# A change to a kernel

A Trainium2 kernel in Tile. Each change is traced through the code before it is run; then its result is given, and at the end why.

## The inputs

From the reference program:

~~~python
D_MODEL = 1024
BATCH = 1
SEQ = 512
DEPTH = 1
GRID_W = 64
CTX_LEN = 256
DN_HEADS = 8
DN_HEAD_DIM = 128
DN_WIDTH = DN_HEADS * DN_HEAD_DIM
SHORT_CONV = 5
CHUNK = 64
POOL_GROUPS = 4
POOL_WINDOWS = (2, 4, 8, 16)
POOL_WIDTH = D_MODEL
POOL_GROUP_DIM = POOL_WIDTH // POOL_GROUPS
D_MIX = DN_WIDTH + POOL_WIDTH
PROJ_SIZES = (3 * DN_WIDTH, 4 * DN_HEADS, DN_WIDTH, POOL_WIDTH, POOL_WIDTH)
D_PROJ = sum(PROJ_SIZES)
PROJ_SPLITS = tuple(int(s) for s in np.cumsum(PROJ_SIZES)[:-1])
EPS = 1e-6
DEPTH_2 = 2
N_HEADS = 8
HEAD_DIM = 64
ATTN_WIDTH = N_HEADS * HEAD_DIM
CONV_CH = 512
CONV_K = 31
D_FF = 2816
D_PLE = 256
Q_BLOCK = 128
FFN_RES = 0.5
Q0 = 0
K0 = Q0 + ATTN_WIDTH
V0 = K0 + ATTN_WIDTH
F0 = V0 + ATTN_WIDTH
C0 = F0 + N_HEADS
GA0 = C0 + 2 * CONV_CH
GC0 = GA0 + D_MODEL
IN_COLS = GC0 + D_MODEL
_drawn_inputs = setup_inputs
def setup_inputs(seed=0):
    out = dict(first_inputs(seed))
    for name, value in second_inputs(seed + 1).items():
        if name != "x":
            out[name + "_2"] = value
    return out
def setup_inputs(seed=0):
    import zlib
    import numpy as np
    out = dict(_drawn_inputs(seed))
    spreads = {}
    factors = {'ctx': 3.077, 'c_ctx': 3.66, 'b_mod': 4.848, 'conv_b_2': 3.861, 'g_ple_2': 5.145}
    for name, (base, spread) in spreads.items():
        noise = np.random.default_rng([zlib.crc32(name.encode()), seed]).standard_normal(out[name].shape)
        drawn = base * np.exp(spread * noise) if base else spread * noise
        out[name] = __import__('jax').numpy.asarray(drawn.astype(out[name].dtype))
    for name, factor in factors.items():
        out[name] = (out[name] * factor).astype(out[name].dtype)
    return out
~~~

## The kernel

This version passes the check below. Parts that the changes do not touch are left out, as marked.

~~~python
import numpy as np
from contextlib import ExitStack
import concourse.bass as bass
import concourse.tile as tile
from concourse import mybir
F32 = mybir.dt.float32
F32R = mybir.dt.float32r
AF = mybir.ActivationFunctionType
ALU = mybir.AluOpType
PSUM = bass.MemoryType.PSUM
P = 128
S = 512
D = 1024
KD = D // P
# ... lines 15 to 17 left out
GRP = 8
UNIT = 4
# ... lines 20 to 72 left out
class Stream:
# ... lines 74 to 77 left out
        self.raw = {}
    def _load(self, u):
# ... lines 80 to 83 left out
        if g not in self.raw:
            self.raw = {g: self.pool.tile([P, GRP * P], F32, tag="wraw", name="wraw", bufs=3)}
# ... lines 86 to 91 left out
        hi = self.pool.tile([P, UNIT * P], F32R, tag="whi", name="whi", bufs=3)
        lo = self.pool.tile([P, UNIT * P], F32R, tag="wlo", name="wlo", bufs=3)
# ... lines 94 to 97 left out
    def get(self, key, n=1):
# ... lines 99 to 104 left out
        hi, lo = self.units[u]
# ... lines 106 to 112 left out
def make_consts(tc, kk, cpool):
    nc = tc.nc
    kk.ident = cpool.tile([P, P], F32, name="ident")
    nc.gpsimd.memset(kk.ident, 0.0)
    nc.gpsimd.affine_select(out=kk.ident, in_=kk.ident, compare_op=ALU.not_equal, fill=1.0, base=0,
                            pattern=[[-1, P]], channel_multiplier=1)
    kk.ones = {}
    for n in (1024, 512):
        t = cpool.tile([P, P], F32, name=f"ones{n}")
        nc.vector.memset(t, 1.0 / n)
        kk.ones[n] = t
    kk.epsb = cpool.tile([P, 1], F32, name="epsb")
    nc.vector.memset(kk.epsb, EPS)
    kk.identr = cpool.tile([P, P], F32R, name="identr")
    nc.vector.tensor_copy(kk.identr, kk.ident)
def mm3(nc, ps, w, x, start, stop):
    wh, wl = w
    xh, xl = x
    nc.tensor.matmul(ps, lhsT=wh, rhs=xh, start=start, stop=False)
    nc.tensor.matmul(ps, lhsT=wh, rhs=xl, start=False, stop=False)
    nc.tensor.matmul(ps, lhsT=wl, rhs=xh, start=False, stop=stop)
def split_scaled(nc, hi, lo, src, scale):
    nc.scalar.activation(hi, src, AF.Copy, scale=scale)
    nc.vector.scalar_tensor_tensor(lo, src, scale, hi.bitcast(F32), op0=ALU.mult, op1=ALU.subtract)
def split(nc, hi, lo, src):
    nc.scalar.copy(hi, src)
    nc.vector.tensor_tensor(lo, src, hi.bitcast(F32), op=ALU.subtract)
def par_col(par, po, name, l, m, j=0):
    o = po[name][0] + (l * po[name][1] + m) * po[name][2] + j
    return par[:, o:o + 1]
def block2(tc, kk, W, h, xp, x0, sq0, p_t, par, out_t):
    nc = tc.nc
    with ExitStack() as ctx:
        cp = ctx.enter_context(tc.tile_pool(name="b2c", bufs=1))
# ... lines 147 to 152 stand in the diff
        CV = ("gh8", "gl8", "gh9", "gl9", "gh10", "gl10", "cy0", "cy1")
        po = kk.paroff
        def pcol(name, l, m, j=0):
            return par_col(par, po, name, l, m, j)
        def tmp(name="t", shape=(P, S), dt=F32):
            return tp.tile(list(shape), dt, tag="t", name=name, bufs=NB)
        def psum(name):
            return acc.tile([P, S], F32, tag="acc", name=name)
        def paux(name, shape=(P, S)):
            return aux.tile(list(shape), F32, tag="aux", name=name)
        qk2 = [[[cp.tile([66, S], F32R, name=f"{n}2{b}{i}") for n in "qk"] for i in range(2)] for b in range(2)]
        ones2 = tmp("ones2")[64:66]
# ... lines 165 to 169 left out
        mt = tmp("mt", (P, P))
# ... lines 171 to 174 left out
        xh, xl = x0
        nx = [[None] * KD, [None] * KD]
        st = K()
        def mtile(i, name, dt=F32R):
            return mp.tile([P, S], dt, tag=f"m{i}", name=name)
        def prep(m, gname, l, alt=False):
            if alt:
                nx[0][m], nx[1][m] = mtile(2 * m, f"nh{m}"), mtile(2 * m + 1, f"nl{m}")
            else:
                nx[0][m] = xp.tile([P, S], F32R, tag=f"xh{m}", name=f"xh{m}")
# ... lines 185 to 189 left out
        def sumsq(m):
# ... lines 191 to 193 left out
            else:
                t = tmp("sqm")
                nc.scalar.activation(t, h[m], AF.Square)
                nc.vector.tensor_tensor(st.sq, st.sq, t, op=ALU.add)
        def rstd(dst, ps, rows=P):
            s = tmp("rs")[:, :dst.shape[-1]]
            nc.scalar.activation(s, ps, AF.Sqrt, bias=kk.epsb)
# ... lines 201 to 204 left out
        def norm(sq=None, n=1024):
            sq = st.sq if sq is None else sq
            ps = paux("ssps")
            nc.tensor.matmul(ps, lhsT=kk.ones[n], rhs=sq, start=True, stop=True)
            R = cp.tile([P, S], F32, tag="R", name="R", bufs=2)
            rstd(R, ps)
            return R
        def proj(name, l, col, ps=None, k_n=KD, x=None):
            ps = psum("pj") if ps is None else ps
            x = (xh, xl) if x is None else x
# ... lines 215 to 218 left out
        def proj_steps(ps, name, l, col):
            for k in range(KD):
                mm3(nc, ps, W.get((name, l, k * P, col)), (xh[k], xl[k]), k == 0, k == KD - 1)
                yield
        def token_sums(sq):
            ps = paux("ts", (P, 8))
            for t in range(4):
                nc.tensor.matmul(ps[:, 2 * t:2 * t + 2], lhsT=sq[:, t * P:t * P + P], rhs=kk.ones[1024][:, 0:2],
# ... lines 227 to 233 stand in the diff
            nc.vector.tensor_tensor(s, v, s, op=ALU.mult)
            nc.vector.scalar_tensor_tensor(r, s, 1.5, r, op0=ALU.add, op1=ALU.mult)
        def spread(r):
            ps = paux("spread")
            for t in range(4):
                nc.tensor.matmul(ps[:, t * P:t * P + P], lhsT=r[:, t:t + 1].to_broadcast([P, P]), rhs=kk.ident,
# ... lines 240 to 247 stand in the diff
            nc.vector.tensor_tensor(v[1], v[1], r[0], op=ALU.mult)
            nc.vector.tensor_tensor(v[1], v[1], r[0], op=ALU.mult)
            nc.vector.tensor_scalar(v[1], v[1], EPS, None, op0=ALU.add)
            token_rstd(r[1], v[1])
            nc.vector.tensor_tensor(r[1], r[1], r[0], op=ALU.mult)
            R = cp.tile([P, S], F32, tag="R", name="R", bufs=2)
            nc.scalar.copy(R, spread(r[1]))
            def scale_h():
                Rh = tmp("Rh")
                nc.scalar.copy(Rh, spread(r[0]))
                for m in range(KD):
                    nc.vector.tensor_tensor(h[m], h[m], Rh, op=ALU.mult)
            return R, scale_h
        def ffn(l, wi, wo, after, first=False):
            if first:
                R, scale_h = first_norm()
            else:
                R = norm()
            for half in range(2):
                gh, gl = [], []
                for jj in range(HALF):
# ... lines 269 to 271 left out
                    a = tmp("fa")
                    nc.vector.tensor_tensor(a, pa, R, op=ALU.mult)
                    nc.scalar.activation(a, a, AF.Silu)
                    b = tmp("fb")
                    nc.vector.tensor_tensor(b, pb, R, op=ALU.mult)
# ... lines 277 to 294 left out
        def mixer(l, after):
            R = norm()
# ... lines 297 to 338 left out
            def conv_steps():
                for cb in range(4):
# ... lines 341 to 344 left out
                    for j in range(29, -1, -1):
                        s = 30 - j
                        nc.vector.scalar_tensor_tensor(yy[:, s:], ca[cb][:, :S - s], pcol("conv_w", l, cb, j),
                                                       yy[:, s:], op0=ALU.mult, op1=ALU.add)
                        yield
                    y.append(yy)
# ... lines 351 to 359 left out
            def heads(hp, qk1, filler):
                rr = [slice(64 * i, 64 * i + 64) for i in range(2)]
                def fill(n):
                    for _ in range(n):
                        next(filler, None)
                pp = [[], []]
                for qb in range(4):
# ... lines 367 to 373 left out
                        nc.tensor.matmul(ps[:, :n], lhsT=q[:, qs], rhs=k[:, :n], start=False, stop=False)
                    fill(FILL[qb])
# ... lines 376 to 382 stand in the diff
                        nc.vector.reciprocal(sm[:, 2:3], sm[:, 1:2])
                        if ENG2["pe"] == "a":
                            nc.scalar.activation(pe, pe, AF.Copy, scale=sm[:, 2:3])
                        else:
                            nc.vector.tensor_scalar(pe, pe, sm[:, 2:3], None, op0=ALU.mult)
                        pp[i].append(pe)
                    taps(TAPS1[qb])
                po_ = paux("o")
                for kb in range(4):
                    n = S - kb * P
                    pts = []
                    for i in range(2):
                        ps = paux("pt")
                        for qb in range(kb, 4):
                            nc.tensor.transpose(ps[:, (qb - kb) * P:(qb - kb) * P + P], pp[i][qb][:, kb * P:kb * P + P],
                                                kk.ident)
                        t = mtile(8 + kb % 2 * 4 + 2 * i, "pt", F32)[:, :n]
                        copy = nc.scalar.copy if ENG2["pt"][i] == "a" else nc.vector.tensor_copy
                        copy(t, ps[:, :n])
                        pts.append(t)
                    fill(FILL[4 + kb])
                    for i, r in enumerate(rr):
# ... lines 405 to 409 left out
                taps(TAPS0)
            pst = paux("sst", (P, 8))
# ... lines 412 to 418 stand in the diff
                wh, wl = W.get(("w_in_2", l, k * P, 1024), 4)
                for t in range(4):
                    ts = slice(t * P, t * P + P)
                    nc.tensor.matmul(vps[t], lhsT=xh[k][:, ts], rhs=wh, start=k == 0, stop=False)
                    nc.tensor.matmul(vps[t], lhsT=xl[k][:, ts], rhs=wh, start=False, stop=False)
                    nc.tensor.matmul(vps[t], lhsT=xh[k][:, ts], rhs=wl, start=False, stop=k == KD - 1)
            vt = [mtile(t, f"vt{t}", F32) for t in range(4)]
            for t in range(4):
                nc.scalar.activation(vt[t], vps[t], AF.Copy, scale=Rt[:, 2 * t:2 * t + 1])
            taps(TAPSV)
            pf = proj("f_2", l, 0)
            z = tmp("z")[0:72]
            nc.vector.tensor_tensor(z, pf[0:72], R[0:72], op=ALU.mult)
            bf = par[0:72, po["b_f"][0] + l:po["b_f"][0] + l + 1]
            nc.vector.tensor_scalar(z, z, bf, None, op0=ALU.add)
            e = tmp("e")[0:72]
            nc.scalar.activation(e, z, AF.Abs)
            nc.scalar.activation(e, e, AF.Exp, scale=-1.0)
            nc.scalar.activation(e, e, AF.Ln, bias=1.0)
            nc.vector.scalar_tensor_tensor(e, z, 0.0, e, op0=ALU.min, op1=ALU.subtract, reverse1=True)
            c = tmp("c")[0:72]
            nc.vector.tensor_tensor_scan(c, e, e, 0.0, op0=ALU.add, op1=ALU.max)
            cs.append(cp.tile([72, S], F32R, tag="cs", name="cs"))
            nc.scalar.copy(cs[0], c)
            nc.vector.tensor_tensor(cs[0][64:72], c[64:72], cs[0][64:72].bitcast(F32), op=ALU.subtract)
            gates = []
            def gate_steps(i):
                pg = psum("pj")
                yield from proj_steps(pg, "w_in_2", l, 2568 + i * P)
                g = tmp("ga")
                nc.vector.tensor_tensor(g, pg, R, op=ALU.mult)
# ... lines 450 to 469 left out
            def conv_out():
                taps(200)
                sq = tmp("ysq")
# ... lines 473 to 513 left out
        def ple(l, after):
            R = norm()
            pr = [gp.tile([P, S], F32, tag=f"gh{8 + k}", name="pr") for k in range(2)]
            ph, pl = [], []
            for k in range(2):
                nc.sync.dma_start(pr[k], p_t[l, k * P:k * P + P, :])
                a, b = gt(k, "h", "ph"), gt(k, "l", "pl")
                split(nc, a, b, pr[k])
                ph.append(a)
                pl.append(b)
            gates = []
            for i in range(KD + 1):
                if i < KD:
                    pg = proj("w_ple_gate_2", l, i * P)
                    g = tmp("pg")
                    nc.vector.tensor_tensor(g, pg, R, op=ALU.mult)
                    nc.scalar.activation(g, g, AF.Sigmoid)
                    gates.append(g)
# ... lines 532 to 538 left out
        for l in range(2):
            ffn(l, "w_ff1_in_2", "w_ff1_out_2", lambda m: prep(m, "g_mix", l), first=l == 0)
            mixer(l, lambda m: prep(m, "g_ff2", l))
            ffn(l, "w_ff2_in_2", "w_ff2_out_2", lambda m: prep(m, "g_ple", l))
            if l == 0:
# ... lines 544 to 551 stand in the diff
        for m in range(KD):
            t = tmp("fin")
            nc.vector.scalar_tensor_tensor(t, h[m], pcol("g_final", 0, m), R, op0=ALU.mult, op1=ALU.mult)
# ... lines 555 to 559 left out
def par_block2(a):
    cols, off, at = [], {}, 0
    def add(name, arr, nb, nj):
        nonlocal at
        cols.append(arr)
        off[name] = (at, nb, nj)
        at += arr.shape[1]
# ... lines 567 to 584 left out
NX = 512
NCX = 256
NT = NX + NCX
# ... lines 588 to 591 left out
PAIRS = [[2 * i, 2 * i + 1, 2 * i + 8, 2 * i + 9] for i in range(4)]
# ... lines 593 to 597 left out
def order1():
# ... lines 599 to 603 left out
    def mod(bs):
# ... lines 605 to 647 left out
def par_block1(a):
    cols, off, at = [], {}, 0
    def add(name, arr):
        nonlocal at
        cols.append(np.asarray(arr, np.float32))
        off[name] = at
        at += arr.shape[1]
    add("gain", blocks(a["norm_gain"], 8))
    add("b_mod", blocks(a["b_mod"], 24))
# ... lines 657 to 663 left out
    add("a_log", np.broadcast_to(np.asarray(a["a_log"]).reshape(1, 16), (P, 16)))
# ... lines 665 to 672 left out
    return out.reshape(4, 512)
def block1(tc, kk, W, h, xp, hp, xt, ctxt, par1, po, rcnt, prep2):
    nc = tc.nc
# ... lines 676 to 686 stand in the diff
        def tmp(name="t", shape=(P, S), dt=F32):
            return tp.tile(list(shape), dt, tag="t", name=name, bufs=5)
        def scaled(key, dst, src, scale=None):
# ... lines 690 to 694 left out
            elif scale is None:
                nc.scalar.copy(dst, src)
# ... lines 697 to 700 left out
        def pchn(name):
            return chn.tile([P, S], F32, tag="chn", name=name)
        def pmis(name):
            return mis.tile([P, S], F32, tag="mis", name=name)
        def triangle(dst, op, fill, pattern, base=0, cm=1, init=0.0):
            nc.gpsimd.memset(dst, init)
            nc.gpsimd.affine_select(out=dst, in_=dst, compare_op=op, fill=fill, base=base,
                                    pattern=pattern, channel_multiplier=cm)
        cons = {}
        for d in range(2):
            t = tmp("tri", (P, P))
            triangle(t, ALU.is_ge, 0.0, [[1, P] if d == 0 else [-1, P]], cm=-1 if d == 0 else 1, init=1.0)
            cons["tri", d] = t
            m = tmp("m", (P, P))
            triangle(m, ALU.is_ge, NEG, [[1, P] if d == 0 else [-1, P]], cm=-1 if d == 0 else 1)
# ... lines 716 to 718 left out
        for b in (16, 32, 64):
# ... lines 720 to 723 left out
            for t in range(2):
                lo = b if t == 0 else 0
                nc.gpsimd.affine_select(out=mv[:, :, t], in_=mv[:, :, t], compare_op=ALU.is_ge, fill=0.0, base=-lo,
                                        pattern=[[-2 * b, g], [0, b]], channel_multiplier=1)
                nc.gpsimd.affine_select(out=mv[:, :, t], in_=mv[:, :, t], compare_op=ALU.is_ge, fill=0.0, base=lo + b - 1,
                                        pattern=[[2 * b, g], [0, b]], channel_multiplier=-1)
# ... lines 730 to 736 stand in the diff
            nc.gpsimd.affine_select(out=zt, in_=zt, compare_op=ALU.not_equal, fill=1.0, base=base,
                                    pattern=[[-1, 16]], channel_multiplier=1)
        nc.vector.tensor_copy(zs, zt)
        DD = []
        for i in range(1):
            lt = cp.tile([112, 16, 16], F32, name=f"Lt{i}")
            nc.gpsimd.memset(lt, 0.0)
            xx = cp.tile([112, 16, 16], F32, name=f"Xx{i}")
            nc.gpsimd.memset(xx, 0.0)
# ... lines 746 to 774 stand in the diff
            for m in range(KD):
                t = cp.tile([P, NX], F32, tag=f"o{m}", name=f"raw{m}")
                nc.sync.dma_start(t, xt[m * P:m * P + P, :])
                raw[0].append(t)
        def load_ctx():
            for tag, m, n in (("E", 0, 3), ("E", 3, 3), ("B", 6, 2)):
                t = cp.tile([P, 3, NCX], F32, tag=tag, name=f"rawc{m}", bufs=2)
                nc.sync.dma_start(t[:, :n], ctxt[m * P:(m + n) * P, :].rearrange("(m p) n -> p m n", p=P))
                raw[1].extend(t[:, j] for j in range(n))
        def load_mod(i):
            for c in MODW[i]:
                if c == "w":
                    t = W.pool.tile([P, 8 * P], F32, tag="wraw", name="mw", bufs=3)
                else:
                    t = cp.tile([P, 8 * P if c == "K" else 12 * P], F32, tag="QK" if c == "K" else c, name="mw", bufs=2)[:, :8 * P]
                W.group(len(mods), t)
                mods.append(t)
        def newton(r, v, s):
            nc.vector.scalar_tensor_tensor(s, r, -0.5, r, op0=ALU.mult, op1=ALU.mult)
            nc.vector.tensor_tensor(s, v, s, op=ALU.mult)
# ... lines 795 to 845 stand in the diff
                early.extend((pacc("px"), (pchn if j else pacc)("pc")[:, :NCX]) for j in range(len(EARLY)))
            for k in range(2 * i, 2 * i + 2):
                for (name, col), (px, pc) in zip(EARLY, early):
                    w = W.get((name, 0, k * P, col))
# ... lines 850 to 862 stand in the diff
        load_mod(3)
        modulated(1)
# ... lines 865 to 871 left out
        def project(col, with_ctx, name="w_in"):
            px = pacc("px")
            pc = pacc("pc")[:, :NCX] if with_ctx else None
            for k in range(KD):
                w = W.get((name, 0, k * P, col))
                if with_ctx:
                    mm3(nc, pc, w, (ch_[k], cl_[k]), k == 0, k == KD - 1)
                mm3(nc, px, w, (xh[k], xl[k]), k == 0, k == KD - 1)
            return px, pc
        def chunk(tc_, tx_, c):
            return tc_[:, c * P:c * P + P] if c < 2 else tx_[:, c * P - NCX:c * P - NCX + P]
        px, pc = early[0]
        abc, abx = tmp("abc")[0:32, :NCX], tmp("abx")[0:32]
        nc.scalar.copy(abc, pc[0:32])
        nc.scalar.copy(abx, px[0:32])
        pt = pmis("abN")
        for c in range(6):
# ... lines 889 to 899 stand in the diff
        nc.scalar.activation(e, e, AF.Exp, scale=-1.0)
        nc.scalar.activation(e, e, AF.Ln, bias=1.0)
        nc.vector.scalar_tensor_tensor(e, z, 0.0, e, op0=ALU.max, op1=ALU.add)
        nc.vector.scalar_tensor_tensor(g_, e, -1.0, ea.unsqueeze(1).to_broadcast([P, 6, 16]), op0=ALU.mult, op1=ALU.mult)
        pg = pmis("G")
# ... lines 905 to 912 left out
        nc.scalar.activation(eG, G, AF.Exp)
        nc.vector.tensor_scalar(negeG, eG, -1.0, None, op0=ALU.mult)
        nc.vector.tensor_tensor(etail, gl, G, op=ALU.subtract)
        nc.scalar.activation(etail, etail, AF.Exp)
# ... lines 917 to 923 stand in the diff
        GT = cp.tile([80, NT], F32R, name="GT")
        for a, b in ((0, 2), (2, 6)):
            pt = pmis("GT")
            for c in range(a, b):
                nc.tensor.transpose(pt[0:80, (c - a) * P:(c - a) * P + P], G2[:, c, :], kk.ident)
# ... lines 929 to 935 stand in the diff
        turn = [0]
        def conv5(px, pc, blk, dst):
# ... lines 938 to 942 left out
            lo = 2 if pc is not None else NCX + 4
            n = NT + 6 - 2 - lo
# ... lines 945 to 951 stand in the diff
                nc.vector.scalar_tensor_tensor(t, u[:, lo + j - 2:lo + j - 2 + n], w[j], t, op0=ALU.mult, op1=ALU.add)
            if dst is None:
                for o, k in ((2, NCX), (NCX + 4, NX)):
                    nc.scalar.activation(u[:, o:o + k], t[:, o - 2:o - 2 + k], AF.Silu)
                return u[:, 2:NT + 4]
# ... lines 957 to 960 left out
        def k_in(hd):
# ... lines 962 to 966 left out
            for a, b in ((0, 2), (2, 6)):
                pt = pmis("kNp")
# ... lines 969 to 975 stand in the diff
                    nc.scalar.activation(junk[:, :P], st.kN[:, c], AF.Square, accum_out=ss[:, 0, c:c + 1])
                else:
                    nc.vector.scalar_tensor_tensor(junk[:, :P], st.kN[:, c], 1.0, st.kN[:, c], op0=ALU.mult, op1=ALU.mult,
                                                   accum_out=ss[:, 0, c:c + 1])
            nc.vector.tensor_scalar(ss[:, 0], ss[:, 0], EPS, None, op0=ALU.add)
            nc.scalar.activation(ss[:, 1], ss[:, 0], AF.Sqrt)
            nc.vector.reciprocal(ss[:, 2], ss[:, 1])
            nc.vector.tensor_tensor(ss[:, 3], ss[:, 0], ss[:, 2], op=ALU.mult)
# ... lines 984 to 990 stand in the diff
            st.rn = ss[:, 1]
            return st
        def v_in(st):
# ... lines 994 to 997 left out
            for a, b in ((0, 2), (2, 6)):
                pt = pmis("vNp")
                for c in range(a, b):
                    nc.tensor.transpose(pt[:, (c - a) * P:(c - a) * P + P], vT[:, tok(c)], kk.ident)
                for c in range(a, b):
                    scaled("vN", st.v[:, c], pt[:, (c - a) * P:(c - a) * P + P], st.rn[:, c:c + 1])
        def q_in(st):
            hd = st.hd
            px, _ = project(hd * P, False)
            st.qT = cp.tile([P, NX], F32, tag="qT", name="qT", bufs=2)
            conv5(px, None, hd, st.qT)
            qs = tmp("qsq")
            nc.scalar.activation(qs, st.qT, AF.Square)
# ... lines 1011 to 1017 stand in the diff
            kc = [st.kT[:, tok(c)] for c in range(6)]
            st.E = E = []
            for d in range(2):
                r = 8 * d + hd
                e = cp.tile([P, 6, P], F32, tag="E", name="E", bufs=2)
                E.append(e)
                for a, b in ((0, 2), (2, 6)):
                    n = (b - a) * P
                    ps = pmis("Ep")
                    nc.tensor.matmul(ps[:, :n], lhsT=zs[:, r:r + 1].to_broadcast([80, P]), rhs=GT[:, a * P:b * P],
                                     start=True, stop=False)
                    nc.tensor.matmul(ps[:, :n].rearrange("p (c r) -> p c r", r=P), lhsT=kk.identr,
                                     rhs=cons["maskr", d].unsqueeze(1).to_broadcast([P, b - a, P]), start=False, stop=True)
                    for c in range(a, b):
                        nc.scalar.activation(e[:, c], ps[:, (c - a) * P:(c - a) * P + P], AF.Exp, bias=negG[:, c, r:r + 1])
            st.B = cp.tile([P, 6, P], F32, tag="B", name="B", bufs=2)
            for c in range(6):
                scaled("B", st.B[:, c], E[1][:, c], st.ga[:, 0, c, 1:2])
            for c in range(6):
                nc.vector.scalar_tensor_tensor(st.B[:, c], E[0][:, c], st.ga[:, 0, c, 0:1], st.B[:, c], op0=ALU.mult, op1=ALU.add)
            for a, b in ((0, 2), (2, 6)):
                ps = pmis("KK")
# ... lines 1040 to 1047 left out
            lr = tmp("lr")[0:48, :256].rearrange("p (r c) -> p r c", c=16)
            nc.sync.dma_start(lr, db.rearrange("m b r c -> (m b) r c"))
# ... lines 1050 to 1057 left out
            st.P = cp.tile([P, 6, 2, P], F32, tag="P", name="Pm", bufs=2)
            st.Q = cp.tile([P, 6, 2, P], F32, tag="Q", name="Qm", bufs=2)
# ... lines 1060 to 1106 left out
        def chains(st):
# ... lines 1108 to 1111 left out
            SS = [cp.tile([P, P], F32, tag=f"S{d}", name="S", bufs=1) for d in range(2)]
            order = ((0, 1, 2, 3, 4, 5), (1, 0, 5, 4, 3, 2))
            seen = set()
            for i in range(6):
                for d in range(2):
# ... lines 1117 to 1121 left out
                    ps = pchn("chn")
                    pa, py = ps[:, 0:P], ps[:, P:2 * P]
                    if i > 0:
                        nc.tensor.matmul(pa, lhsT=kc[c], rhs=Sd, start=True, stop=True)
                        if isx:
                            po2 = pchn("po")
                            pb, po_ = po2[:, 0:P], po2[:, P:2 * P]
                            nc.tensor.matmul(pb, lhsT=st.qT[:, x * P:x * P + P], rhs=Sd, start=True, stop=True)
                        rhs = tp.tile([P, P], F32, tag="rhs", name="rhs", bufs=2)
# ... lines 1131 to 1134 left out
                    if i < 5:
                        y2 = tp.tile([P, P], F32, tag="y2", name="y2", bufs=2)
                        scaled("y2", y2, py, st.ga[:, 1, c, d:d + 1])
# ... lines 1138 to 1142 left out
                    if isx:
                        y1 = tp.tile([P, P], F32, tag="y1", name="y1", bufs=2)
                        scaled("y1", y1, py, st.ga[:, 0, c, d:d + 1])
# ... lines 1146 to 1148 left out
                            scaled("O", O[:, x], pb, eG[:, c, r:r + 1])
                            seen.add(c)
                        nc.tensor.matmul(po_, lhsT=st.QK[:, d, x], rhs=y1, start=True, stop=True)
# ... lines 1152 to 1158 stand in the diff
            nc.vector.scalar_tensor_tensor(f[:, 0], f[:, 0], 1.0 / P, st.sq, op0=ALU.mult, op1=ALU.add)
            nc.scalar.activation(f[:, 1], f[:, 0], AF.Sqrt)
            nc.vector.reciprocal(f[:, 2], f[:, 1])
            newton(f[:, 2], f[:, 0], f[:, 3])
            ps = pmis("oTp")
            for x in range(4):
                scaled("fs", st.O[:, x], st.O[:, x], f[:, 2, x:x + 1])
                nc.tensor.transpose(ps[:, x * P:x * P + P], st.O[:, x], kk.ident)
            nc.vector.scalar_tensor_tensor(z, ps, pcol("dn_gain"), z, op0=ALU.mult, op1=ALU.mult)
            oT.append(z)
        def zproj(hd):
            px, _ = project(3104 + hd * P, False)
# ... lines 1171 to 1194 left out
                        finish(prev, zd)
            prev = st
        for m in range(KD):
# ... lines 1198 to 1209 stand in the diff
        dsp = ((dt[:, 0], dt[:, 1]), (dt[:, 2], yl2[:, 0]))
        yt = cp.tile([P, 3, S], F32R, tag="Q", name="ysp", bufs=2)
        yp = ((yt[:, 0], yt[:, 1]), (yt[:, 2], yl2[:, 1]))
        boxes = [t.rearrange("p (r c) -> p r c", c=64) for t in (qt[:, 1024:], cp.tile([P, S], F32, tag="qT", name="box", bufs=2))]
        zps = [cp.tile([P, 6, P], F32, tag=t, name="zp", bufs=2).rearrange("p c r -> p (c r)")[:, :S] for t in ("kN", "vN")]
        for t in ups:
            nc.gpsimd.memset(t, 0.0)
        nc.gpsimd.memset(rows, 0.0)
        def pool_in(g):
            w = POOLS[g]
            rc = tmp("rcn")
            nc.sync.dma_start(rc, rcnt[g:g + 1, :].to_broadcast([P, S]))
            for e in range(2):
                px, _ = project(4128 + (2 * g + e) * P, False)
                up = ups[e]
                scaled("up", up[:, :, 8:72], px.rearrange("p (r c) -> p r c", c=64))
                cur, lo, hi_, k = up, 8 - w // 2, 72 + w // 2 - 1, 1
                while k < w:
                    s1, s2 = (1, 0) if k == 1 else (k // 2, k // 2)
                    lo, hi_ = lo + s1, hi_ - s2
                    nxt = cns[0] if cur is not cns[0] else cns[1]
                    dst = nxt[:, :, lo:hi_] if 2 * k < w else rows[:, 4:12]
                    if 2 * k == w:
                        lo, hi_ = 8, 72
                    nc.vector.tensor_tensor(dst, cur[:, :, lo - s1:hi_ - s1], cur[:, :, lo + s2:hi_ + s2], op=ALU.add)
                    cur, k = nxt, 2 * k
                box = boxes[e]
                if w == 16:
                    v4 = rns[0]
# ... lines 1239 to 1242 left out
                else:
                    cur, off, lo, hi_, k = rows, 4, -(w // 2), 8 + w // 2 - 1, 1
                    while k < w:
                        s1, s2 = (1, 0) if k == 1 else (k // 2, k // 2)
                        lo, hi_ = lo + s1, hi_ - s2
                        last = 2 * k == w
                        nxt = box if last else rns[0] if cur is not rns[0] else rns[1]
                        if last:
                            lo, hi_ = 0, 8
# ... lines 1252 to 1259 left out
        def pool_mid(g):
            for e in range(2):
                px, _ = project(5152 + (2 * g + e) * P, False)
# ... lines 1263 to 1295 left out
        slots = []
# ... lines 1297 to 1319 left out
def tile_main(tc, xt, ctxt, w1, w2, p1, p2, rcnt, pt, out_t, off1, off2):
    nc = tc.nc
    with ExitStack() as ctx:
        cp = ctx.enter_context(tc.tile_pool(name="cp", bufs=1))
        wp = ctx.enter_context(tc.tile_pool(name="wp", bufs=1))
        hp = ctx.enter_context(tc.tile_pool(name="hp", bufs=1))
        xp = ctx.enter_context(tc.tile_pool(name="xp", bufs=1))
        kk = K()
        kk.sqp = cp
        kk.paroff = off2
        make_consts(tc, kk, cp)
        par = cp.tile([P, p2.shape[1]], F32, name="par2")
# ... lines 1332 to 1360 left out
def kernel(**inputs):
# ... lines 1362 to 1366 left out
    for name, a in arrays.items():
        feed[f"in_{name}_dram"] = a
        args.append(nc.dram_tensor(f"in_{name}_dram", a.shape, mybir.dt.from_np(a.dtype), kind="ExternalInput").ap())
    args.append(nc.dram_tensor("out_0_dram", (D, S), F32, kind="ExternalOutput").ap())
# ... lines 1371 to 1375 left out
~~~

## The check

Each version is built for the chip and then run in the instruction-level simulator with its race detector on. The run must end, and the outputs must be finite and agree with the reference within bounds. A version can fail by a data race, a semaphore race, a deadlock, NaN or inf, wrong values, a read of memory that it has not written, or a refusal by the build. The simulator fills memory that was never written with NaN and refuses most reads of bytes that still belong to an earlier tile. Tile gives a tile its slot at its first write; tiles of one tag take their slots in the order in which the code first writes them, while other ready work may be reordered; a deadlock over slots is found when the kernel is built.

## Change 1, to the kernel above

~~~diff
--- before.py
+++ after.py
@@ -147,6 +147,7 @@
         mp = ctx.enter_context(tc.tile_pool(name="b2m", bufs=1))
         gp = ctx.enter_context(tc.tile_pool(name="b2g", bufs=1))
         tp = ctx.enter_context(tc.tile_pool(name="b2t", bufs=1))
+        sp = ctx.enter_context(tc.tile_pool(name="b2s", bufs=1))
         acc = ctx.enter_context(tc.tile_pool(name="b2a", bufs=BANKS2[0], space=PSUM))
         aux = ctx.enter_context(tc.tile_pool(name="b2u", bufs=BANKS2[1], space=PSUM))
         NB = 6
@@ -227,7 +228,7 @@
                                  start=True, stop=True)
             return ps[:, ::2]
         def token_rstd(r, v):
-            s = cp.tile([P, 4], F32, tag="ts", name="ts", bufs=2)
+            s = sp.tile([P, 4], F32, tag="ts", name="ts", bufs=2)
             nc.scalar.activation(s, v, AF.Sqrt)
             nc.vector.reciprocal(r, s)
             nc.vector.scalar_tensor_tensor(s, r, -0.5, r, op0=ALU.mult, op1=ALU.mult)
@@ -240,8 +241,8 @@
                                  start=True, stop=True)
             return ps
         def first_norm():
-            v = [cp.tile([P, 4], F32, name=f"fv{i}") for i in range(2)]
-            r = [cp.tile([P, 4], F32, name=f"fr{i}") for i in range(2)]
+            v = [sp.tile([P, 4], F32, name=f"fv{i}") for i in range(2)]
+            r = [sp.tile([P, 4], F32, name=f"fr{i}") for i in range(2)]
             for i in range(2):
                 nc.vector.tensor_scalar(v[i], token_sums(sq0[i]), EPS if i == 0 else 0.0, None, op0=ALU.add)
             token_rstd(r[0], v[0])
@@ -376,7 +377,7 @@
                     for i, ps in enumerate(pss):
                         o = ps[:, :n]
                         nc.tensor.matmul(ps[:, qs], lhsT=kk.identr, rhs=maskr, start=False, stop=True)
-                        sm = cp.tile([P, 4], F32, tag="sm", name="sm", bufs=4)
+                        sm = sp.tile([P, 4], F32, tag="sm", name="sm", bufs=4)
                         nc.vector.tensor_reduce(sm[:, 0:1], o, axis=mybir.AxisListType.X, op=ALU.max, negate=True)
                         pe = cp.tile([P, n], F32, tag=f"pe{qb}", name="pe", bufs=2)
                         nc.scalar.activation(pe, o, AF.Exp, bias=sm[:, 0:1], accum_out=sm[:, 1:2])
@@ -412,7 +413,7 @@
             for t in range(4):
                 nc.tensor.matmul(pst[:, 2 * t:2 * t + 2], lhsT=st.sq[:, t * P:t * P + P],
                                  rhs=kk.ones[1024][:, 0:2], start=True, stop=True)
-            Rt = cp.tile([P, 8], F32, tag="Rt", name="Rt")
+            Rt = sp.tile([P, 8], F32, tag="Rt", name="Rt")
             rstd(Rt, pst)
             vps = [psum(f"v{t}") for t in range(4)]
             for k in range(KD):
@@ -544,8 +545,8 @@
                 ple(l, lambda m: prep(m, "g_ff1", 1, alt=True))
             else:
                 ple(l, lambda m: sumsq(m))
-        v = cp.tile([P, 4], F32, name="lv")
-        r = cp.tile([P, 4], F32, name="lr")
+        v = sp.tile([P, 4], F32, name="lv")
+        r = sp.tile([P, 4], F32, name="lr")
         nc.vector.tensor_scalar(v, token_sums(st.sq), EPS, None, op0=ALU.add)
         token_rstd(r, v)
         R = spread(r)
@@ -676,11 +677,12 @@
     with ExitStack() as ctx:
         cp = ctx.enter_context(tc.tile_pool(name="b1c", bufs=1))
         tp = ctx.enter_context(tc.tile_pool(name="b1t", bufs=1))
+        sp = ctx.enter_context(tc.tile_pool(name="b1o", bufs=1))
         dp = ctx.enter_context(tc.tile_pool(name="b1d", bufs=2, space=bass.MemoryType.DRAM))
         acc = ctx.enter_context(tc.tile_pool(name="b1a", bufs=BANKS[0], space=PSUM))
         mis = ctx.enter_context(tc.tile_pool(name="b1m", bufs=BANKS[1], space=PSUM))
         chn = ctx.enter_context(tc.tile_pool(name="b1s", bufs=BANKS[2], space=PSUM))
-        par = cp.tile([P, par1.shape[1]], F32, name="par1")
+        par = sp.tile([P, par1.shape[1]], F32, name="par1")
         nc.sync.dma_start(par, par1)
         def pcol(name, i=0, n=1):
             return par[:, po[name] + i:po[name] + i + n]
@@ -730,7 +732,7 @@
             cons["mk", b] = mk
         onesm = cp.tile([P, P], F32, name="onesm")
         nc.vector.memset(onesm, 1.0)
-        zs = cp.tile([80, 16], F32R, name="zsel")
+        zs = sp.tile([80, 16], F32R, name="zsel")
         zt = tmp("zt", (80, 16))
         nc.gpsimd.memset(zt, 0.0)
         for base in (0, -64):
@@ -746,29 +748,32 @@
             nc.gpsimd.affine_select(out=xx, in_=xx, compare_op=ALU.not_equal, fill=1.0, base=0,
                                     pattern=[[1, 16], [-1, 16]], channel_multiplier=0)
             DD.append((lt, xx))
-        cm = cp.tile([P, 2 * KD + 30], F32, name="cm")
+        cm = sp.tile([P, 2 * KD + 30], F32, name="cm")
         nc.vector.memset(cm, 0.0)
         for i, nme in enumerate(("c", "cc")):
             nc.scalar.activation(cm[:, i:2 * KD:2], pcol(nme, 0, 8), AF.Silu)
-        sum4 = cp.tile([P, 2], F32, name="sum4")
+        ea = sp.tile([P, 16], F32, name="ea")
+        nc.scalar.activation(ea, pcol("a_log", 0, 16), AF.Exp)
+        warm = sp.tile([P, 1], F32, name="warm")
+        nc.scalar.activation(warm, kk.epsb, AF.Sqrt)
+        sum4 = sp.tile([P, 2], F32, name="sum4")
         nc.gpsimd.memset(sum4, 0.0)
         for base in range(0, -P, -32):
             nc.gpsimd.affine_select(out=sum4, in_=sum4, compare_op=ALU.not_equal, fill=1.0, base=base,
                                     pattern=[[-1, 2]], channel_multiplier=1)
-        modv = cp.tile([P, 24, 2], F32, name="modv")
+        modv = sp.tile([P, 24, 2], F32, name="modv")
         def modulation(bs, ps, tiles):
             for k in range(KD):
                 o = k % 4 * 32
                 nc.tensor.matmul(ps[o:o + 32], lhsT=cm[:, 2 * k:2 * k + 32], rhs=tiles(k), start=k < 4, stop=k >= 4)
             row = tmp("mrow")
-            with tc.high_priority():
-                nc.scalar.copy(row, ps)
-                pm = pmis("modT")
-                for j in range(4):
-                    nc.tensor.matmul(pm[:, 2 * j:2 * j + 2], lhsT=row[:, j * P:j * P + P], rhs=sum4, start=True, stop=True)
-                for j in (0, 2):
-                    nc.vector.tensor_tensor(modv[:, bs[j]:bs[j] + 2], pm[:, 2 * j:2 * j + 4].rearrange("p (a b) -> p a b", b=2),
-                                            pcol("b_mod", bs[j], 2).unsqueeze(2).to_broadcast([P, 2, 2]), op=ALU.add)
+            nc.scalar.copy(row, ps)
+            pm = pmis("modT")
+            for j in range(4):
+                nc.tensor.matmul(pm[:, 2 * j:2 * j + 2], lhsT=row[:, j * P:j * P + P], rhs=sum4, start=True, stop=True)
+            for j in (0, 2):
+                nc.vector.tensor_tensor(modv[:, bs[j]:bs[j] + 2], pm[:, 2 * j:2 * j + 4].rearrange("p (a b) -> p a b", b=2),
+                                        pcol("b_mod", bs[j], 2).unsqueeze(2).to_broadcast([P, 2, 2]), op=ALU.add)
         raw = [[], []]
         mods = []
         def load_x():
@@ -795,51 +800,51 @@
             nc.vector.scalar_tensor_tensor(r, s, 1.5, r, op0=ALU.add, op1=ALU.mult)
         def squares(i):
             R, n = raw[i], (NX, NCX)[i]
-            sq = cp.tile([P, NT + 6], F32, tag=f"u{n // NX}", name="sq")[:, :n]
+            nt = n // P
+            sq = sp.tile([P, NT + 6], F32, tag=f"u{n // NX}", name="sq")[:, :n]
             nc.scalar.activation(sq, R[0], AF.Square)
             for m in range(1, KD):
                 t = tmp("sqm")[:, :n]
                 nc.scalar.activation(t, R[m], AF.Square)
                 nc.vector.tensor_tensor(sq, sq, t, op=ALU.add)
-            return sq
-        def rms(i, sq):
-            n = (NX, NCX)[i]
-            nt = n // P
             ps = pmis("ss")[:, :2 * nt]
             for c in range(nt):
                 nc.tensor.matmul(ps[:, 2 * c:2 * c + 2], lhsT=sq[:, c * P:c * P + P], rhs=kk.ones[1024][:, 0:2], start=True, stop=True)
-            v, s, r = (tmp("r3")[:, :nt] for _ in range(3))
+            return ps
+        def rms(i, ps):
+            nt = (NX, NCX)[i] // P
+            v, s, r = (sp.tile([P, 4], F32, name="r3")[:, :nt] for _ in range(3))
             nc.vector.tensor_scalar(v, ps[:, ::2], EPS, None, op0=ALU.add)
             nc.scalar.activation(s, v, AF.Sqrt)
             nc.vector.reciprocal(r, s)
             newton(r, v, s)
-            pr = pmis("rr")[:, :n]
+            pr = pchn("rr")[:, :nt * P]
             for c in range(nt):
                 nc.tensor.matmul(pr[:, c * P:c * P + P], lhsT=r[:, c:c + 1].to_broadcast([P, P]), rhs=kk.ident, start=True, stop=True)
-            R = cp.tile([P, NT + 6], F32, tag=f"u{2 + i}", name="rms")[:, :n]
-            nc.scalar.copy(R, pr)
-            return R
-        A = cp.tile([P, KD, 2], F32, name="A")
+            return pr
+        A = sp.tile([P, KD, 2], F32, name="A")
         xh, xl, ch_, cl_ = [], [], [], []
         def modulated(i):
             a = slice(2 * i, 2 * i + 2)
             nc.vector.scalar_tensor_tensor(A[:, a], modv[:, KD + 2 * i:KD + 2 * i + 2], 1.0,
                                            pcol("gain", 2 * i, 2).unsqueeze(2).to_broadcast([P, 2, 2]), op0=ALU.add, op1=ALU.mult)
-            for m in range(2 * i, 2 * i + 2):
-                a = xp.tile([P, S], F32R, tag=f"xh{m}", name=f"xh{m}")
-                b = xp.tile([P, S], F32R, tag=f"xl{m}", name=f"xl{m}")
-                xh.append(a)
-                xl.append(b)
+            ms = range(2 * i, 2 * i + 2)
+            for m in ms:
+                xh.append(xp.tile([P, S], F32R, tag=f"xh{m}", name=f"xh{m}"))
+                xl.append(xp.tile([P, S], F32R, tag=f"xl{m}", name=f"xl{m}"))
                 c = hp.tile([P, S], F32R, tag=f"h{m}", name=f"cx{m}")
                 ch_.append(c[:, :NCX])
                 cl_.append(c[:, NCX:])
-                for j, hi, lo in ((0, a, b), (1, ch_[m], cl_[m])):
-                    t, sh = raw[j][m], modv[:, m, j:j + 1]
+            for j, his, los in ((0, xh, xl), (1, ch_, cl_)):
+                for m in ms:
+                    t = raw[j][m]
                     nc.vector.scalar_tensor_tensor(t, t, A[:, m, j:j + 1], Rm[j], op0=ALU.mult, op1=ALU.mult)
-                    nc.scalar.activation(hi, t, AF.Identity, bias=sh)
-                    nc.vector.scalar_tensor_tensor(lo, t, sh, hi.bitcast(F32), op0=ALU.add, op1=ALU.subtract)
+                    nc.scalar.activation(his[m], t, AF.Identity, bias=modv[:, m, j:j + 1])
+                for m in ms:
+                    nc.vector.scalar_tensor_tensor(los[m], raw[j][m], modv[:, m, j:j + 1], his[m].bitcast(F32),
+                                                   op0=ALU.add, op1=ALU.subtract)
         def first_modulation(i):
-            modulation(PAIRS[i], pchn("mod"), lambda k: mods[4 * i + k // 2][:, k % 2 * 4 * P:(k % 2 + 1) * 4 * P])
+            modulation(PAIRS[i], pmis("mod"), lambda k: mods[4 * i + k // 2][:, k % 2 * 4 * P:(k % 2 + 1) * 4 * P])
         early = []
         def early_steps(i):
             if not early:
@@ -850,13 +855,13 @@
                     mm3(nc, px, w, (xh[k], xl[k]), k == 0, k == KD - 1)
                     mm3(nc, pc, w, (ch_[k], cl_[k]), k == 0, k == KD - 1)
         W.i = 16 * GRP
-        load_mod(0)
         load_x()
         load_ctx()
-        load_mod(1)
-        load_mod(2)
+        for i in range(3):
+            load_mod(i)
+        ss = [squares(i) for i in range(2)]
+        Rm = [rms(i, ss[i]) for i in range(2)]
         first_modulation(0)
-        Rm = [rms(i, squares(i)) for i in range(2)]
         modulated(0)
         first_modulation(1)
         early_steps(0)
@@ -889,11 +894,9 @@
             nc.tensor.transpose(pt[:, c * 32:c * 32 + 32], chunk(abc, abx, c), kk.ident[0:32, 0:32])
         ptv = pt[:, 0:192].rearrange("p (c r) -> p c r", r=32)
         def gcol(name):
-            return cp.tile([P, 6, 16], F32, name=name)
+            return sp.tile([P, 6, 16], F32, name=name)
         z, e, g_ = (tmp(n)[:, :96].rearrange("p (c r) -> p c r", r=16) for n in ("gz", "ge", "gg"))
         beta = gcol("beta")
-        ea = cp.tile([P, 16], F32, name="ea")
-        nc.scalar.activation(ea, pcol("a_log", 0, 16), AF.Exp)
         nc.vector.tensor_tensor(z, ptv[:, :, 0:16], pcol("dt_bias", 0, 16).unsqueeze(1).to_broadcast([P, 6, 16]), op=ALU.add)
         nc.scalar.activation(beta, ptv[:, :, 16:32], AF.Sigmoid)
         nc.scalar.activation(e, z, AF.Abs)
@@ -917,7 +920,7 @@
         nc.scalar.activation(egl, gl, AF.Exp)
         G2 = tmp("G2")[:, :480].rearrange("p (c r) -> p c r", r=80)
         nc.vector.memset(G2, 0.0)
-        Gr = cp.tile([P, 6, 16], F32R, name="Gr")
+        Gr = sp.tile([P, 6, 16], F32R, name="Gr")
         nc.vector.tensor_copy(Gr, G)
         nc.vector.tensor_copy(G2[:, :, 0:16], Gr.bitcast(F32))
         nc.vector.tensor_tensor(G2[:, :, 64:80], G, Gr.bitcast(F32), op=ALU.subtract)
@@ -929,7 +932,7 @@
             nc.vector.tensor_copy(GT[:, a * P:b * P], pt[0:80, :(b - a) * P])
         us = {}
         for i in range(4):
-            u = cp.tile([P, NT + 6], F32, tag=f"u{i}", name=f"u{i}")
+            u = sp.tile([P, NT + 6], F32, tag=f"u{i}", name=f"u{i}")
             for o in (0, NCX + 2, NT + 4):
                 nc.gpsimd.memset(u[:, o:o + 2], 0.0)
             us[i] = u
@@ -945,7 +948,7 @@
             if pc is not None:
                 scaled("uc", u[:, 2:2 + NCX], pc)
             scaled("ux", u[:, NCX + 4:NT + 4], px)
-            t = tp.tile([P, NT + 2], F32, tag="cv", name="cv", bufs=1)[:, :n]
+            t = sp.tile([P, NT + 2], F32, tag="cv", name="cv", bufs=1)[:, :n]
             w = [pcol("conv_w", blk * 5 + j) for j in range(5)]
             nc.scalar.activation(t, u[:, lo:lo + n], AF.Copy, scale=w[2])
             for j in (0, 1, 3, 4):
@@ -969,7 +972,7 @@
                 for c in range(a, b):
                     nc.tensor.transpose(pt[:, (c - a) * P:(c - a) * P + P], st.kT[:, tok(c)], kk.ident)
                 scaled("kN", st.kN[:, a:b], pt[:, :(b - a) * P].rearrange("p (c r) -> p c r", r=P))
-            ss = cp.tile([P, 4, 6], F32, tag="ssk", name="ssk", bufs=2)
+            ss = sp.tile([P, 4, 6], F32, tag="ssk", name="ssk", bufs=2)
             junk = tmp("junk")
             for c in range(6):
                 if ENG["sq"] == "a":
@@ -984,7 +987,7 @@
             nc.vector.tensor_tensor(ss[:, 3], ss[:, 3], ss[:, 1], op=ALU.add)
             nc.vector.tensor_scalar(ss[:, 1], ss[:, 3], 0.5, None, op0=ALU.mult)
             nc.vector.reciprocal(ss[:, 2], ss[:, 0])
-            st.ga = cp.tile([P, 2, 6, 2], F32, tag="ga", name="ga", bufs=2)
+            st.ga = sp.tile([P, 2, 6, 2], F32, tag="ga", name="ga", bufs=2)
             rec = ss[:, 2].unsqueeze(2).to_broadcast([P, 6, 2])
             nc.vector.tensor_tensor(st.ga[:, 0], beta[:, :, hd::8], rec, op=ALU.mult)
             nc.vector.tensor_tensor(st.ga[:, 1], st.ga[:, 0], etail[:, :, hd::8], op=ALU.mult)
@@ -1011,7 +1014,7 @@
             pq = pmis("ssq")
             for c in range(4):
                 nc.tensor.matmul(pq[:, 2 * c:2 * c + 2], lhsT=qs[:, c * P:c * P + P], rhs=onesm[:, 0:2], start=True, stop=True)
-            st.sq = cp.tile([P, 4], F32, tag="ssq", name="ssq", bufs=2)
+            st.sq = sp.tile([P, 4], F32, tag="ssq", name="ssq", bufs=2)
             nc.vector.tensor_scalar(st.sq, pq[:, 0:8:2], EPS, P * EPS, op0=ALU.add, op1=ALU.mult)
         def pre(st):
             hd = st.hd
@@ -1152,7 +1155,7 @@
                         nc.vector.tensor_tensor(O[:, x], O[:, x], po_, op=ALU.add)
         oT = []
         def finish(st, z):
-            f = cp.tile([P, 4, 4], F32, tag="f", name="f", bufs=2)
+            f = sp.tile([P, 4, 4], F32, tag="f", name="f", bufs=2)
             junk = tmp("junk2")
             for x in range(4):
                 nc.scalar.activation(junk[:, x * P:x * P + P], st.O[:, x], AF.Square, accum_out=f[:, 0, x:x + 1])
@@ -1198,12 +1201,12 @@
             t = hp.tile([P, S], F32, tag=f"h{m}", name=f"h{m}")
             nc.sync.dma_start(t, xt[m * P:m * P + P, :])
             h.append(t)
-        ups = [cp.tile([P, NT + 6], F32, tag=f"u{2 + e}", name="up")[:, :640].rearrange("p (r c) -> p r c", c=80) for e in range(2)]
+        ups = [sp.tile([P, NT + 6], F32, tag=f"u{2 + e}", name="up")[:, :640].rearrange("p (r c) -> p r c", c=80) for e in range(2)]
         cns = [cp.tile([P, 6, P], F32, tag="E", name="cn", bufs=2).rearrange("p c r -> p (c r)")[:, :640].rearrange("p (r c) -> p r c", c=80)
                for _ in range(2)]
         qt = cp.tile([P, 1536], F32, tag="Q", name="rows", bufs=2)
         rows = qt[:, :1024].rearrange("p (r c) -> p r c", c=64)
-        rns = [tp.tile([P, 14, 64], F32, tag="cv", name="rn0", bufs=1),
+        rns = [sp.tile([P, 14, 64], F32, tag="cv", name="rn0", bufs=1),
                cp.tile([P, 14, 64], F32, tag="B", name="rn1", bufs=2)]
         yl2 = cp.tile([P, 2, S], F32R, tag="QK", name="yl2", bufs=2)
         dt = cp.tile([P, 3, S], F32R, tag="P", name="dsp", bufs=2)
~~~

### Trace

1. The diff, in order.
 - block2 opens an SBUF pool `sp` ("b2s", bufs=1). Tiles `ts`, `fv{i}`, `fr{i}`, `sm`, `Rt`, `lv`, `lr` move into it with unchanged shapes, tags and bufs.
 - block1 opens `sp` ("b1o", bufs=1). `par1`, `zsel`, `cm`, `sum4`, `modv`, `A`, the `gcol` tiles, `Gr`, the `u{i}` tags, `cv`, `ssk`, `ga`, `ssq`, `f` move there.
 - `ea` and its Exp move to the front, and a `warm` Sqrt is added.
 - `modulation` loses `tc.high_priority()`.
 - `squares` now also does the token-sum matmuls and returns PSUM (`mis`). `rms` takes that PSUM, allocates v, s, r as `sp.tile([P, 4], F32, name="r3")`, puts the broadcast in `pchn("rr")` instead of `pmis`, and returns the PSUM tile without a copy.
 - `modulated` is split into passes over j and m.
 - `first_modulation` uses `pmis("mod")` instead of `pchn`.
 - Load order becomes x, ctx, mod 0 to 2; squares and rms precede the first modulation.
 - `ups` and `rns[0]` follow their tags into `sp`.

2. block2 moves. `sm` keeps `tag="sm"` and `bufs=4`, and `ts` keeps `bufs=2`. `fv0`, `fv1`, `fr0`, `fr1`, `lv`, `lr` have six different names. Are two live tiles put in one slot here? No: each untagged tile has its own name, and the tagged ones keep their counts. `Rt` has one buffer, as before. Closed.

3. block1 tags that must stay in one pool. `u{n // NX}` in `squares` gives u1 for n=512 and u0 for n=256. `us[i]` and `ups` (u2, u3) are also in `sp` now, and `cv` in `conv5` and `rns[0]` both moved. No moved tag is left partly in `cp` in the printed lines. The bytes for u0 to u3 (774·4 = 3096 each) move rather than grow. Added growth is `warm` and the r3 tiles, a few bytes before padding. The total cannot be formed from the printed lines.

4. `ea` and `warm`. `ea` reads `pcol("a_log", 0, 16)`, part of `par`, which `nc.sync.dma_start(par, par1)` writes before. Its later reader is the `g_` line, and it is untagged with a unique name. `warm` reads `kk.epsb`, set in `make_consts`. It is never read, which leaves no unwritten read. Both are ScalarE activations on SBUF. Closed.

5. `modulation` without priority. The row copy, four matmuls and two adds are the same instructions with the same operands. The `high_priority` block printed no semaphore, so no wait goes with it. Only scheduling changes.

6. `modulated`. For i=0, m=0,1 are appended to `xh`, `xl`, `ch_`, `cl_` before `his[m]` and `los[m]` are indexed. For i=3, m=6,7 index lists of length 8. Each `raw[j][m]` is scaled in place, then read by the Identity and by the lo pass, both after it in code order. `Rm[j]` is now a PSUM operand of `scalar_tensor_tensor`, with `t` and `A` in SBUF. The Trainium skill's PSUM page allows VectorE one tensor input from PSUM, so the operand is legal.

7. PSUM banks. `ss[0]` and `ss[1]` sit in `mis`, each read once by the first `tensor_scalar` in `rms`, then free for `mod` and `modT`. `rr` for i=0 and i=1 hold two `chn` banks until `modulated(3)`. `early_steps` takes `pchn` for j=1 and up. Does that leave a slot? The bank counts are in `BANKS`, which stands in a left-out line, so this stays open and carries no weight.

8. Load order. ctx takes two E slots and one B slot before the mod tiles. Whether a `MODW` entry names E or B is left out. No finding from it.

9. `rms` scratch. Before, `tmp("r3")` used `tag="t"` with `bufs=5`, so v, s, r took three of five slots. Now:
 `v, s, r = (sp.tile([P, 4], F32, name="r3")[:, :nt] for _ in range(3))`
 No tag and no bufs are given, the pool has bufs=1, and all three tiles carry one name. Does each get its own slot? An untagged tile takes its name as its tag: tiles of one tag share `bufs` slots, and the default is the name. The passing code fits that reading: `t = cpool.tile([P, P], F32, name=f"ones{n}")` runs twice from one variable in a bufs=1 pool, with both tiles kept in `kk.ones`, and only the names differ. `fv{i}`, `fr{i}` and the four-index `qk2` names follow the same habit. So three tiles of tag "r3" share one slot.

10. Running `rms(0, ss[0])`, nt=4, one slot:
 - `tensor_scalar(v, ps[:, ::2], ...)` is the first write of v, and v takes the slot.
 - `nc.scalar.activation(s, v, AF.Sqrt)` is the first write of s. It needs the slot, which is free only after every accessor of v is done.
 - Accessors of v include this activation itself, which reads v, and `nc.vector.tensor_tensor(s, v, s, op=ALU.mult)` in `newton`.
 - That `newton` line needs s, which needs the slot that v holds. The activation also waits for a release that depends on itself.
 The cycle is closed inside two lines. Reordering other ready work cannot break it, since no other instruction frees the slot. r is a third tile with the same need, live to the `pr` matmuls.

11. Could the three tiles escape by v being finished early? No: v is read by the very instruction that first writes s, so it cannot be released before s has a slot. `rms(1, ss[1])`, nt=2, would add three more tiles to the same slot and never gets there.

12. Weighing. Every operand tested in steps 2 to 6 is legal and written before it is read. Steps 7 and 8 rest on left-out constants. Step 10 is certain on every schedule: one slot, three tiles live together. A deadlock over slots is found when the kernel is built, so it is met before any value is computed. The forecast is a deadlock at build, in `rms`, on the slot of "r3".

Verdict before the run: it deadlocks (chance of passing: 5 in 100).

### Result

The version deadlocked.

~~~text
DeadlockException: Deadlock detected!
Tile up_5828 (needed by I-5841, InstMemset from kernel.py::1219) is waiting for a slot of tag 'u2' of pool 'b1o' (bufs=1); all of that tag's slots are held by u2_658.
Tile up_5829 (needed by I-5842, InstMemset from kernel.py::1219) is waiting for a slot of tag 'u3' of pool 'b1o' (bufs=1); all of that tag's slots are held by u3_662.
Tile r3_286 (needed by I-289, InstActivation from kernel.py::818) is waiting for a slot of tag 'r3' (without tag= or offset=, a tile's tag is its name) of pool 'b1o' (bufs=1); all of that tag's slots are held by r3_285.
Tile Qm_2010 (needed by I-2026, InstMemset from kernel.py::1067) is waiting for a slot of tag 'Q' of pool 'b1c' (bufs=2); all of that tag's slots are held by Qm_1318, Qm_801.
Tile Pm_2009 (needed by I-2014, InstMemset from kernel.py::1067) is waiting for a slot of tag 'P' of pool 'b1c' (bufs=2); all of that tag's slots are held by Pm_1317, Pm_800.
Tile whi_516 (needed by I-518, InstTensorCopy from kernel.py::95) is waiting for a slot of tag 'whi' (without tag= or offset=, a tile's tag is its name) of pool 'wp' (bufs=3); all of that tag's slots are held by whi_372, whi_376, whi_451.
Tile wraw_928 (needed by I-929, InstDMACopy from kernel.py::86) is waiting for a slot of tag 'wraw' (without tag= or offset=, a tile's tag is its name) of pool 'wp' (bufs=3); all of that tag's slots are held by wraw_449, wraw_563, wraw_856.
If the tiles on a line above must be live at the same time, raise bufs= for their tag or give some of them another tag.
  line 1374, in kernel: with tile.TileContext(nc) as tc:
~~~

## Trying a fix

Steps 9 and 10 found it: `r3_286`, needed by the InstActivation at line 818, is `s`; `r3_285`, holding the one slot of tag 'r3' of pool 'b1o', is `v`. The other lines likely queue behind it. A repair needs three slots for `v`, `s` and `r`.

~~~diff
--- before.py
+++ after.py
@@ -814,5 +814,5 @@
         def rms(i, ps):
             nt = (NX, NCX)[i] // P
-            v, s, r = (sp.tile([P, 4], F32, name="r3")[:, :nt] for _ in range(3))
+            v, s, r = (sp.tile([P, 4], F32, tag="r3", name="r3", bufs=3)[:, :nt] for _ in range(3))
             nc.vector.tensor_scalar(v, ps[:, ::2], EPS, None, op0=ALU.add)
             nc.scalar.activation(s, v, AF.Sqrt)
~~~

With three slots, v, s and r live together, and the second call of `rms` takes slots whose last readers, `newton` and the `pr` matmuls, need nothing later. Two more slots of 16 bytes per partition before padding are a small space risk. The larger one was hidden: both `rr` tiles hold `chn` banks until `modulated(3)` while `early_steps` takes more, and `BANKS` is left out. Passing is still the likelier end. Chance of passing: 80 in 100.

The patched version passed the check.

The pass confirms that three slots under tag `r3` close the deadlock. Only that line differs, so the other slots in the message needed no repair of their own. It also shows that the space total, which the printed lines do not give, and the `chn` banks, left open because `BANKS` is left out, suffice; the patched version was not run on a chip. It cures the fault for the check and keeps the whole change. The second `rms` call reuses the first call's three slots, so each tile waits for an earlier one's last reader.

## Why change 1 failed

The deciding rule is that tiles which must be live together need as many slots as there are tiles, and a tile without a tag takes its name as its tag. The message states the default itself, and `b1o` is opened with `bufs=1`. Before the change the three tiles came from `tmp("r3")`, whose `tag="t"` and `bufs=5` protected them.

On a chip. The build stops while the instructions are being ordered, so no program exists and nothing reaches a chip.

The trace in hindsight. The forecast was right. Step 10 decided it, resting on step 9's reading of the default tag, which the message confirms in words. Step 9 miscounts in passing when it calls the `qk2` names four-index: `f"{n}2{b}{i}"` varies in three, `n`, `b` and `i`, and nothing rests on the count.

Step 7 rested on the left-out `BANKS`, and its "until `modulated(3)`" on a call that is not printed; step 8 rested on the left-out `MODW`. The patched version keeps the same PSUM pools and load order, so both doubts close for the build and the simulator. The space total that step 3 could not form is settled the same way: the patched version gives the scratch tiles three slots, which the two calls share, and fits.

To carry over. When scratch tiles move from a helper with a shared tag and several buffers to a direct `tile()` call in a `bufs=1` pool, check that the tiles live at the same time have names or tags of their own, or a tag with enough `bufs` for all of them, because the default tag is the name.
